# A change to a kernel

A Trainium2 kernel in Tile. Each change is traced through the code before it is run; then its result is given, and at the end why.

## The inputs

From the reference program:

~~~python
D_MODEL = 1024
BATCH = 1
SEQ = 512
DEPTH = 1
D_MIX = D_MODEL
A_WIDTH = D_MIX // 4
A_GROUPS = 4
A_GROUP_DIM = A_WIDTH // A_GROUPS
A_CHUNK = 128
B_WIDTH = D_MIX // 4
B_EXPAND = 64
B_HEADS = B_WIDTH // B_EXPAND
B_KDIM = B_EXPAND
B_VDIM = B_WIDTH // B_HEADS
B_FDIM = B_HEADS * B_KDIM
B_CHUNK = 128
C_WIDTH = D_MIX - A_WIDTH - B_WIDTH
C_HEAD_DIM = 64
C_HEADS = C_WIDTH // C_HEAD_DIM
C_BLOCK = 128
COL_WIDTHS = (A_WIDTH, A_WIDTH, A_WIDTH,
              B_FDIM, B_FDIM, B_WIDTH, B_WIDTH,
              C_WIDTH, C_WIDTH, C_WIDTH, C_WIDTH, C_HEADS)
D_IN = 3 * A_WIDTH + 2 * B_FDIM + 2 * B_WIDTH + 4 * C_WIDTH + C_HEADS
NORM_EPS = 1e-6
F_FLOOR = 1e-30
DEPTH_2 = 2
N_MIXERS = 2
N_LAYERS_A = (DEPTH_2 + 1) // 2
N_LAYERS_B = DEPTH_2 // 2
D_FF = 2752
FFN_HALF = 0.5
ROPE_THETA = 500000.0
ROT_FRAC = 4
Q_BLOCK = 128
EPS = 1e-6
N_MOD = 9
A_HEADS = 16
A_HEAD_DIM = 64
A_KV_DIM = 64
IDX_HEADS = 8
IDX_DIM = 64
TOPK_MAX = 256
A_Q = A_HEADS * A_HEAD_DIM
def setup_inputs(seed=0):
    out = dict(first_inputs(seed))
    for name, value in second_inputs(seed + 1).items():
        if name != "x":
            out[name + "_2"] = value
    return out
def setup_inputs(seed=0):
    import zlib
    import numpy as np
    out = dict(_drawn_inputs(seed))
    spreads = {}
    factors = {'gmlp_ln_g': 6.423,
     'gmlp_ln_b': 28.315,
     'gmlp_b_s': 3.071,
     'hgrn_onorm_g': 3.442,
     'diff_lambda_2': 8.0,
     'diff_subln_2': 33.191}
    for name, (base, spread) in spreads.items():
        noise = np.random.default_rng([zlib.crc32(name.encode()), seed]).standard_normal(out[name].shape)
        drawn = base * np.exp(spread * noise) if base else spread * noise
        out[name] = __import__('jax').numpy.asarray(drawn.astype(out[name].dtype))
    for name, factor in factors.items():
        out[name] = (out[name] * factor).astype(out[name].dtype)
    return out
~~~

## The kernel

This version passes the check below. Parts that the changes do not touch are left out, as marked.

~~~python
import math
from contextlib import ExitStack
import numpy as np
import concourse.bass as bass
import concourse.tile as tile
from concourse import mybir
from concourse._compat import with_exitstack
from concourse.masks import make_identity
F32 = mybir.dt.float32
F32R = mybir.dt.float32r
I32 = mybir.dt.int32
AF = mybir.ActivationFunctionType
OP = mybir.AluOpType
AX = mybir.AxisListType
PSUM = bass.MemoryType.PSUM
DRAM = bass.MemoryType.DRAM
S = 512
NT = 4
D = 1024
KD = 8
DFF = 2752
EPS = 1e-6
BIG = 1.0e30
RAW = 2048
SPL = 1024
MAGIC = 0x5F3759DF
def dram(ap, offset, dims):
    return bass.AP(tensor=ap.tensor, offset=ap.offset + offset, ap=[list(d) for d in dims])
@with_exitstack
def tile_two_blocks(
    ctx: ExitStack,
    tc: tile.TileContext,
    x_in, norm_g, w_in, w_out, ln_g, ln_b, w_s, b_s, hgrn_lb, onorm_g, fox_b_f, final_g,
    c_in, positions, ada_w, ada_b, pre_norm, post_norm, ffn_gate, ffn_up, ffn_down,
    dsa_w_in, dsa_w_out, diff_w_in, diff_w_out, diff_lambda, diff_subln,
    out, stop=None,
):
    nc = tc.nc
    V, A, G, T, SY = nc.vector, nc.scalar, nc.gpsimd, nc.tensor, nc.sync
    consts = ctx.enter_context(tc.tile_pool(name="consts", bufs=1))
    xpool = ctx.enter_context(tc.tile_pool(name="xpool", bufs=1))
    hpool = ctx.enter_context(tc.tile_pool(name="hpool", bufs=1))
    rawp = ctx.enter_context(tc.tile_pool(name="rawp", bufs=3))
    splp = ctx.enter_context(tc.tile_pool(name="splp", bufs=3))
    work = ctx.enter_context(tc.tile_pool(name="work", bufs=2))
    small = ctx.enter_context(tc.tile_pool(name="small", bufs=4))
    modp = ctx.enter_context(tc.tile_pool(name="modp", bufs=2))
    psum = ctx.enter_context(tc.tile_pool(name="psum", bufs=1, space=PSUM))
    drp = ctx.enter_context(tc.tile_pool(name="drp", bufs=1, space=DRAM))
    BANKS = {"g": 4, "s": 2, "t": 1, "o": 1}
    def ps(tag, shape=(128, 512)):
        return psum.tile(list(shape), F32, name=f"ps_{tag}", bufs=BANKS[tag])
    x = xpool.tile([128, NT, D], F32, name="x0", tag="x")
    for i in range(NT):
        SY.dma_start(x[:, i, :], x_in[0, i * 128:(i + 1) * 128, :])
    ident = consts.tile([128, 128], F32, name="ident")
    make_identity(nc, ident)
    ones = consts.tile([128, 128], F32, name="ones")
    V.memset(ones, 1.0)
    def score_mask(pool):
        z = pool.tile([128, 512], F32, name="zmask")
        V.memset(z, 0.0)
        G.affine_select(z[:, 384:512], z[:, 384:512], pattern=[[-1, 128]], compare_op=OP.is_ge,
                        fill=BIG, base=0, channel_multiplier=1)
        return z
    vrow = work.tile([128, 3, 128], F32, name="w4")
    V.memset(vrow, 0.0)
# ... lines 68 to 71 left out
    for l in range(2):
        SY.dma_start(vrow[0:72, 1 + l, :], ada_b[l].rearrange("(k p) -> k p", p=128))
    vps = ps("t", [128, 3, 128])
    for l in range(3):
        T.transpose(vps[:, l, :], vrow[:, l, :], ident)
    vcol = consts.tile([128, 66], F32, name="vcol")
    V.tensor_copy(vcol, vps[:, 0, 0:66])
    bcol = consts.tile([128, 2, 72], F32, name="bcol")
    V.tensor_copy(bcol, vps[:, 1:3, 0:72])
    cond = consts.tile([128, KD], F32, name="cond")
    A.activation(cond, vcol[:, 8:16], AF.Silu)
    def rsqrt_(v, n):
        y = small.tile([128, n], F32, name=f"rs_y{n}")
        t = small.tile([128, n], F32, name=f"rs_t{n}")
        V.tensor_scalar(t.bitcast(I32), v.bitcast(I32), 1, None, op0=OP.arith_shift_right)
        V.tensor_scalar(y.bitcast(I32), t.bitcast(I32), -1, MAGIC, op0=OP.mult, op1=OP.add)
        for _ in range(3):
            V.tensor_tensor(t, y, y, op=OP.mult)
            V.scalar_tensor_tensor(t, t, -0.5, v, op0=OP.mult, op1=OP.mult)
            V.scalar_tensor_tensor(y, t, 1.5, y, op0=OP.add, op1=OP.mult)
        return y
    def rstd_of(ss, n, dim):
        v = small.tile([128, n], F32, name=f"rs_v{n}")
        V.tensor_scalar(v, ss, 1.0 / dim, EPS, op0=OP.mult, op1=OP.add)
        return rsqrt_(v, n)
    def raw_load(src_ap, a, b):
        r = rawp.tile([128, RAW], F32, name="raw")
        rv = r[:, :a * b].rearrange("p (a b) -> p a b", a=a)
        SY.dma_start(rv, src_ap)
        return rv
    def split(view, a, b):
        h = splp.tile([128, SPL], F32R, name="w_hi")
        l = splp.tile([128, SPL], F32R, name="w_lo")
        hv = h[:, :a * b].rearrange("p (a b) -> p a b", a=a)
        lv = l[:, :a * b].rearrange("p (a b) -> p a b", a=a)
        A.activation(hv, view, AF.Copy)
        V.tensor_tensor(lv, view, hv.bitcast(F32), op=OP.subtract)
        return hv, lv
    def slab(w2d, k0, nk, e0, ne):
        e = w2d.shape[-1]
        return dram(w2d, k0 * 128 * e + e0, [[e, 128], [128 * e, nk], [1, ne]])
    def new_h():
        hi = hpool.tile([128, KD, S], F32R, name="h_hi")
        lo = hpool.tile([128, KD, S], F32R, name="h_lo")
        return hi, lo
    def mm3(pt, wh, wl, xh, xl, first, last):
        T.matmul(pt, wh, xh, start=first, stop=False)
        T.matmul(pt, wh, xl, start=False, stop=False)
        T.matmul(pt, wl, xh, start=False, stop=last)
    def proj_t(w2d, e0, ne, h, evac):
        hh, hl = h
        et = 0
        for c0 in range(0, ne, 256):
            n = min(256, ne - c0)
            rv = raw_load(slab(w2d, 0, KD, e0 + c0, n), KD, n)
            for t0 in range(0, n, 128):
                m = min(128, n - t0)
                wh, wl = split(rv[:, :, t0:t0 + m], KD, m)
                pt = ps("g")
                for k in range(KD):
# ... lines 132 to 135 left out
    def proj_n(segs, n, h, evac, kt=KD):
        hh, hl = h
        pts = [ps("g") for _ in range(NT)]
        kr, ks = RAW // n, SPL // n
        for r0 in range(0, kt, kr):
            rk = min(kr, kt - r0)
            r = rawp.tile([128, RAW], F32, name="raw")
            rv = r[:, :rk * n].rearrange("p (a b) -> p a b", a=rk)
            o = 0
            for (w2d, e0, ne) in segs:
                SY.dma_start(rv[:, :, o:o + ne], slab(w2d, r0, rk, e0, ne))
                o += ne
            for s0 in range(0, rk, ks):
                sk = min(ks, rk - s0)
                wh, wl = split(rv[:, s0:s0 + sk, :], sk, n)
                for j in range(sk):
                    k = r0 + s0 + j
                    for i in range(NT):
                        tk = slice(i * 128, (i + 1) * 128)
                        p = pts[i][:, :n]
                        T.matmul(p, hh[:, k, tk], wh[:, j, :], start=k == 0, stop=False)
# ... lines 157 to 162 left out
    def run_bg(n=1):
        for _ in range(n):
            if bg:
                bg.pop(0)()
    mods = {}
    def gemv(layer, c0):
        rv = raw_load(slab(ada_w[layer], 0, KD, c0, 256), KD, 256)
        acc = rv[:, 0, :]
        V.tensor_scalar(acc, acc, cond[:, 0:1], None, op0=OP.mult)
        for k in range(1, KD):
            V.scalar_tensor_tensor(acc, rv[:, k, :], cond[:, k:k + 1], acc, op0=OP.mult, op1=OP.add)
        return acc
    def mod_scale_shift(layer, sub):
        m = mods.setdefault((layer, sub), {})
        def task(kind, qt):
            def go():
                if qt == 0:
                    m[kind] = modp.tile([128, KD], F32, name=f"mod{kind}")
                acc = gemv(layer, (3 * sub + kind) * D + qt * 256)
                dst = m[kind][:, qt * 2:qt * 2 + 2]
                pt = ps("t", [128, 2, 128])
                for j in range(2):
                    T.transpose(pt[:, j, :], acc[:, j * 128:(j + 1) * 128], ident)
                V.tensor_reduce(dst, pt, axis=AX.X, op=OP.add)
                o = (3 * sub + kind) * 8 + qt * 2
                V.tensor_tensor(dst, dst, bcol[:, layer, o:o + 2], op=OP.add)
                if kind == 1:
                    o = 16 + (layer * 3 + sub) * 8 + qt * 2
                    V.scalar_tensor_tensor(dst, dst, 1.0, vcol[:, o:o + 2], op0=OP.add, op1=OP.mult)
            return go
        return [task(kind, qt) for kind in range(2) for qt in range(4)]
    def mod_gate(layer, sub):
        m = mods.setdefault((layer, sub), {})
        def task(qt):
            def go():
                if qt == 0:
                    m["g"] = modp.tile([128, D], F32, name="gp", bufs=1)
                    r = rawp.tile([128, RAW], F32, name="raw")
                    SY.dma_start(r[:, 0:D], dram(ada_b, (layer * 9 + 3 * sub + 2) * D, [[0, 128], [1, D]]))
                    SY.dma_start(r[:, D:2 * D], dram(post_norm, (layer * 3 + sub) * D, [[0, 128], [1, D]]))
                    V.tensor_copy(m["g"], r[:, 0:D])
                    m["post"] = r[:, D:2 * D]
                acc = gemv(layer, (3 * sub + 2) * D + qt * 256)
                pt = ps("t", [128, 256])
                T.matmul(pt, ones, acc, start=True, stop=True)
                c = slice(qt * 256, (qt + 1) * 256)
                gv = m["g"][:, c]
                V.tensor_tensor(gv, pt, gv, op=OP.add)
                V.scalar_tensor_tensor(gv, gv, 1.0 if sub == 1 else 0.5, m["post"][:, c], op0=OP.mult, op1=OP.mult)
            return go
        return [task(qt) for qt in range(4)]
    class Norm:
        def __init__(self, scale, shift):
            self.scale, self.shift = scale, shift
            self.h = None
            self.xn = {}
        def tok(self, i, xn=None):
            ss = small.tile([128, 1], F32, name="ss_x")
            if xn is None:
                xn = work.tile([128, D], F32, name="w4")
            A.activation(xn, x[:, i, :], AF.Square, accum_out=ss)
            r = rstd_of(ss, 1, D)
            V.tensor_scalar(xn, x[:, i, :], r, None, op0=OP.mult)
            if self.h is None:
                self.h = new_h()
            hh, hl = self.h
            for b in range(2):
                pt = ps("to"[b], [128, 4, 128])
                for j in range(4):
                    k = b * 4 + j
                    T.transpose(pt[:, j, :], xn[:, k * 128:(k + 1) * 128], ident)
                for j in range(4):
                    k = b * 4 + j
                    if self.shift is None:
                        V.tensor_scalar(pt[:, j, :], pt[:, j, :], self.scale[:, k:k + 1], None, op0=OP.mult)
                    else:
                        V.tensor_scalar(pt[:, j, :], pt[:, j, :], self.scale[:, k:k + 1],
                                        self.shift[:, k:k + 1], op0=OP.mult, op1=OP.add)
                split_to(hh, hl, (slice(None), slice(b * 4, b * 4 + 4), slice(i * 128, (i + 1) * 128)), pt)
    def split_to(hh, hl, sl, src, copy_eng=None):
        A.activation(hh[sl], src, AF.Copy)
        V.tensor_tensor(hl[sl], src, hh[sl].bitcast(F32), op=OP.subtract)
    def residual_post(i, pa, pb, g):
        ss = small.tile([128, 2], F32, name="ss_y")
        j = work.tile([128, D], F32, name="w4")
        A.activation(j[:, :512], pa, AF.Square, accum_out=ss[:, 0:1])
        A.activation(j[:, 512:], pb, AF.Square, accum_out=ss[:, 1:2])
        s1 = small.tile([128, 1], F32, name="ss_1")
        V.tensor_tensor(s1, ss[:, 0:1], ss[:, 1:2], op=OP.add)
        r = rstd_of(s1, 1, D)
        for hf, p in ((0, pa), (1, pb)):
            c = slice(hf * 512, (hf + 1) * 512)
            V.scalar_tensor_tensor(p, p, r, g[:, c], op0=OP.mult, op1=OP.mult)
            V.tensor_tensor(x[:, i, c], p, x[:, i, c], op=OP.add)
        return j
    def out_proj(w2d, lhs, done, tail):
        rows = w2d.shape[0]
        kt = (rows + 127) // 128
        accs = [[ps(a), ps(b)] for a, b in ("to", "gg", "gg", "ss")]
        def block(i, k, half, wh, wl):
            xh, xl = lhs(k, i)
            for hf in range(2):
                c = slice(hf * 512, (hf + 1) * 512)
                p = accs[i][hf]
                T.matmul(p, xh, wh[:, c], start=k == 0, stop=False)
                if half:
                    T.matmul(p, xl, wl[0:64, c], start=False, stop=k == kt - 1)
                else:
                    T.matmul(p, xh, wl[:, c], start=False, stop=False)
                    T.matmul(p, xl, wh[:, c], start=False, stop=k == kt - 1)
        held = []
        k = 0
        while k < kt:
            half = rows - k * 128 < 128
            nk = 2 if rows - k * 128 >= 256 else 1
            r = rawp.tile([128, RAW], F32, name="raw")
            rv = r[:, :nk * D].rearrange("p (a b) -> p a b", a=nk)
            if half:
                SY.dma_start(rv[0:64, 0, :], w2d[k * 128:k * 128 + 64, :])
                SY.dma_start(rv[64:128, 0, :], w2d[k * 128:k * 128 + 64, :])
            else:
                SY.dma_start(rv, slab(w2d, k, nk, 0, D))
            for j in range(nk):
                wh, wl = split(rv[:, j:j + 1, :], 1, D)
                wh, wl = wh[:, 0, :], wl[:, 0, :]
                if k + j >= kt - tail:
                    held.append((k + j, half, wh, wl))
                else:
                    for i in range(NT):
                        block(i, k + j, half, wh, wl)
            k += nk
        for i in range(NT):
            for (kk, half, wh, wl) in held:
                block(i, kk, half, wh, wl)
            done(i, accs[i][0], accs[i][1])
    W0 = w_in[0]
    bg += mod_scale_shift(0, 0)
# ... lines 300 to 303 left out
    with tc.tile_pool(name="b1", bufs=1) as b1, tc.tile_pool(name="b1w", bufs=2) as b1w:
        zmask = score_mask(b1)
        bfb = b1.tile([128, 8], F32, name="bfb")
        SY.dma_start(bfb, dram(fox_b_f, 0, [[0, 128], [1, 8]]))
        qkT = xpool.tile([128, 8, S], F32, name="qkT", tag="x")
        qT, kT = qkT[:, 0:4, :], qkT[:, 4:8, :]
        proj_t(W0, 1792, 512, h, lambda e, p: A.activation(qT[:, e, :], p, AF.Copy, scale=-0.125))
        proj_t(W0, 2304, 512, h, lambda e, p: A.activation(kT[:, e, :], p, AF.Copy))
        vg = b1.tile([128, NT, 256], F32, name="vg")
        lf = b1.tile([128, NT, 8], F32, name="lf")
        def ev_avfl(i, p):
            A.activation(vg[:, i, :], p[:, 0:256], AF.Gelu_apprx_tanh)
            V.tensor_tensor(lf[:, i, :], p[:, 256:264], bfb, op=OP.add)
        proj_n([(W0, 256, 256), (W0, 3840, 8)], 264, h, ev_avfl)
        vF = b1.tile([128, NT, 512], F32, name="vF", tag="t3")
        proj_n([(W0, 2816, 512)], 512, h, lambda i, p: A.activation(vF[:, i, :], p, AF.Copy))
        az = b1.tile([128, NT, 8], F32, name="az")
        V.tensor_scalar(az, lf, -1.0, None, op0=OP.mult)
        V.tensor_tensor(az, az, lf, op=OP.min)
        A.activation(az, az, AF.Exp)
        A.activation(az, az, AF.Ln, bias=1.0)
        V.tensor_scalar(lf, lf, 0.0, None, op0=OP.min)
        V.tensor_tensor(lf, az, lf, op=OP.subtract)
        nlT = b1w.tile([8, S], F32, name="nlT", tag="s_sb", bufs=4)
        pt = ps("t", [8, S])
# ... lines 329 to 331 left out
        ncT = b1w.tile([8, S], F32, name="ncT", tag="s_sb", bufs=4)
        one8 = b1w.tile([8, S], F32, name="one8", tag="s_sb", bufs=4)
        V.memset(one8, 1.0)
        V.tensor_tensor_scan(ncT, one8, nlT, 0.0, op0=OP.mult, op1=OP.add)
        cq = b1.tile([128, NT, 8], F32, name="cq")
        pt = ps("t", [128, NT, 8])
# ... lines 338 to 340 left out
        c_dr = drp.tile([8, S], F32, name="c_dr")
        pcT = b1w.tile([8, S], F32, name="pcT", tag="s_sb", bufs=4)
        V.tensor_scalar(pcT, ncT, -1.0, None, op0=OP.mult)
        SY.dma_start(c_dr, pcT)
        yc = b1.tile([128, 4, S], F32, name="yc")
        for hd in range(8):
            pr, off = hd // 2, (hd % 2) * 64
            rows = slice(off, off + 64)
            ckb = b1w.tile([128, S], F32, name="ckb", bufs=1)
            cap = c_dr[hd:hd + 1, :]
            SY.dma_start(ckb, dram(cap, 0, [[0, 128], [1, S]]))
            ckd = b1w.tile([128, NT, 128], F32, name="ckd", bufs=1)
            G.tensor_tensor(ckd, ckb.rearrange("p (a b) -> p a b", a=NT),
                            zmask[:, None, 384:512].to_broadcast([128, NT, 128]), op=OP.add)
            PT = b1w.tile([128, NT, S], F32, name="PT", bufs=2)
            for qb in range(NT):
# ... lines 357 to 359 left out
                s = b1w.tile([128, S], F32, name="s_sb", bufs=4)
                mn = small.tile([128, 2], F32, name="mn")
# ... lines 362 to 367 left out
                mx = small.tile([128, 2], F32, name="mx")
                V.tensor_scalar(mx[:, 0:1], m, -1.0, cq[:, qb, hd:hd + 1], op0=OP.mult, op1=OP.add)
                V.tensor_scalar(mx[:, 1:2], mx[:, 0:1], -1.0, cq[:, qb, hd:hd + 1], op0=OP.mult, op1=OP.add)
                sm = small.tile([128, 2], F32, name="sm")
# ... lines 372 to 385 left out
        qH = b1.tile([128, 2, S], F32, name="qH")
        proj_t(W0, 768, 256, h, lambda e, p: A.activation(qH[:, e, :], p, AF.Silu))
        fz = b1.tile([128, 2, S], F32, name="fz")
        kH = b1.tile([128, 2, S], F32, name="kH")
        def ev_f(e, p):
            A.activation(fz[:, e, :], p, AF.Sigmoid)
            A.activation(kH[:, e, :], p, AF.Sigmoid, scale=-1.0)
        proj_t(W0, 1024, 256, h, ev_f)
        vH = b1.tile([128, NT, 256], F32, name="vH")
        proj_n([(W0, 1280, 256)], 256, h, lambda i, p: V.tensor_copy(vH[:, i, :], p))
        lbc = b1.tile([128, 2], F32, name="lbc")
        lbm = b1.tile([128, 2], F32, name="lbm")
# ... lines 398 to 400 left out
        V.tensor_tensor(lbc, lbc, lbm, op=OP.mult)
        V.tensor_tensor(lbc, lbc, lbc, op=OP.subtract)
        V.tensor_scalar(lbc, lbc, 0.0, 1.0 - 1e-6, op0=OP.max, op1=OP.min)
        V.tensor_scalar(lbm, lbc, -1.0, 1.0, op0=OP.mult, op1=OP.add)
        lmask = b1.tile([128, 8, 128], F32, name="lmask")
        it = b1w.tile([128, 128], I32, name="it", bufs=1)
        is_ = b1w.tile([128, 128], I32, name="is_", bufs=1)
        G.iota(it, pattern=[[1, 128]], base=0, channel_multiplier=0)
        G.iota(is_, pattern=[[0, 128]], base=0, channel_multiplier=1)
        V.tensor_tensor(is_, is_, it, op=OP.bitwise_xor)
        xf = b1w.tile([128, 128], F32, name="xf", bufs=1)
# ... lines 412 to 418 left out
        ob = b1.tile([128, 2, S], F32, name="ob")
        for pr in range(2):
# ... lines 421 to 426 left out
            hw = b1.tile([128, 4, S], F32, name="hw", tag="t3")
            b = hw[:, 0, :]
            levs = xpool.tile([128, 8, S], F32, name="levs", tag="x")
# ... lines 430 to 451 left out
            dec = b1w.tile([128, NT], F32, name="dec")
# ... lines 453 to 468 left out
            for n in range(NT):
                c = slice(n * 128, (n + 1) * 128)
                At = []
                for hh_ in range(2):
                    rows = slice(hh_ * 64, hh_ * 64 + 64)
                    tmp = b1w.tile([128, 8, 128], F32, name="tmp", tag="PT")
# ... lines 475 to 481 left out
                    at = b1w.tile([128, 128], F32, name="at", bufs=3)
# ... lines 483 to 497 left out
        bd = b1.tile([128, 128], F32, name="bd")
# ... lines 499 to 501 left out
        og = b1.tile([128, 1], F32, name="og")
        SY.dma_start(og[0:64, :], onorm_g.rearrange("a p -> p a"))
        SY.dma_start(og[64:128, :], onorm_g.rearrange("a p -> p a"))
        for pr in range(2):
            sq = b1w.tile([128, S], F32, name="s_sb", bufs=4)
# ... lines 507 to 509 left out
            v = b1w.tile([128, S], F32, name="s_sb", bufs=4)
# ... lines 511 to 514 left out
        gT = b1.tile([128, 2, S], F32, name="gT")
        proj_t(W0, 0, 256, h, lambda e, p: A.activation(gT[:, e, :], p, AF.Gelu_apprx_tanh))
        lng = b1.tile([128, 256], F32, name="lng", tag="t1a")
        lnb = b1.tile([128, 256], F32, name="lnb", tag="t1b")
        SY.dma_start(lng, dram(ln_g, 0, [[0, 128], [1, 256]]))
        SY.dma_start(lnb, dram(ln_b, 0, [[0, 128], [1, 256]]))
        bsb = b1.tile([128, 2, 128], F32, name="bsb")
        for j in range(2):
            for o in range(2):
                SY.dma_start(bsb[o * 64:(o + 1) * 64, j, :], dram(b_s, (2 * j + o) * 128, [[0, 64], [1, 128]]))
        vgr = vg.rearrange("p n (g c) -> p (n g) c", g=4)
        mu = b1.tile([128, 16], F32, name="mu")
        V.tensor_reduce(mu, vgr, axis=AX.X, op=OP.add)
        V.tensor_scalar(mu, mu, 1.0 / 64, None, op0=OP.mult)
        V.tensor_tensor(vgr, vgr, mu[:, :, None].to_broadcast([128, 16, 64]), op=OP.subtract)
        sqv = work.tile([128, 16, 64], F32, name="w4")
        A.activation(sqv, vgr, AF.Square)
        V.tensor_reduce(mu, sqv, axis=AX.X, op=OP.add)
        rs = rstd_of(mu, 16, 64)
        V.tensor_tensor(vgr, vgr, rs[:, :, None].to_broadcast([128, 16, 64]), op=OP.mult)
        V.tensor_tensor(vg, vg, lng[:, None, :].to_broadcast([128, NT, 256]), op=OP.mult)
        V.tensor_tensor(vg, vg, lnb[:, None, :].to_broadcast([128, NT, 256]), op=OP.add)
        ws = b1w.tile([128, 4, 128], F32, name="ws", tag="s_sb", bufs=4)
# ... lines 538 to 543 left out
        wT = b1w.tile([128, 4, 128], F32, name="wT", tag="s_sb", bufs=4)
        A.activation(wT, wps, AF.Copy)
        ya = b1.tile([128, 2, S], F32, name="ya")
        for j in range(2):
# ... lines 548 to 555 left out
            V.tensor_tensor(ya[:, j, :], ya[:, j, :], gT[:, j, :], op=OP.mult)
        yh, yl = new_h()
        def gate(e, p):
            src = ya[:, e, :] if e < 2 else ob[:, e - 2, :] if e < 4 else yc[:, e - 4, :]
            z = b1w.tile([128, S], F32, name="s_sb", bufs=4)
            A.activation(z, p, AF.Silu)
            V.tensor_tensor(z, z, src, op=OP.mult)
            split_to(yh, yl, (slice(None), e, slice(None)), z)
        proj_t(W0, 512, 256, h, gate)
        proj_t(W0, 1536, 256, h, lambda e, p: gate(2 + e, p))
        proj_t(W0, 3328, 512, h, lambda e, p: gate(4 + e, p))
        run_bg(99)
        x = xpool.tile([128, NT, D], F32, name="x", tag="x")
        for i in range(NT):
            SY.dma_start(x[:, i, :], x_in[0, i * 128:(i + 1) * 128, :])
        fg = b1w.tile([128, D], F32, name="fg", tag="PT")
        SY.dma_start(fg, dram(final_g, 0, [[0, 128], [1, D]]))
        nxt = Norm(mods[0, 0][1], mods[0, 0][0])
        def done1(i, pa, pb):
            for hf, p in ((0, pa), (1, pb)):
                c = slice(hf * 512, (hf + 1) * 512)
                V.tensor_tensor(x[:, i, c], p, x[:, i, c], op=OP.add)
            ss = small.tile([128, 1], F32, name="ss_x")
            j = work.tile([128, D], F32, name="w4")
            A.activation(j, x[:, i, :], AF.Square, accum_out=ss)
            r = rstd_of(ss, 1, D)
            V.scalar_tensor_tensor(x[:, i, :], x[:, i, :], r, fg, op0=OP.mult, op1=OP.mult)
            nxt.tok(i, j)
        out_proj(w_out[0], lambda k, i: (yh[:, k, i * 128:(i + 1) * 128], yl[:, k, i * 128:(i + 1) * 128]),
                 done1, 3)
    def finish():
        for i in range(NT):
            SY.dma_start(out[0, i * 128:(i + 1) * 128, :], x[:, i, :])
    if stop == "b1":
        return finish()
    def ffn(layer, which, nxt_fn, bgt):
        nonlocal nxt
        hh, hl = nxt.h
        bg.extend(bgt)
        wg, wu, wd = ffn_gate[layer, which], ffn_up[layer, which], ffn_down[layer, which]
        with tc.tile_pool(name="act", bufs=1) as actp:
            ah = actp.tile([128, 22, S], F32R, name="ah")
            al = actp.tile([128, 21, S], F32R, name="al")
            def glu(f, pg, pu):
                m = 128 if f < 21 else 64
                w = work.tile([128, S], F32, name="w2")
                A.activation(w[:m], pg, AF.Silu)
                V.tensor_tensor(pu, pu, w[:m], op=OP.mult)
                lo = al[:, f, :] if f < 21 else ah[64:128, f, :]
                A.activation(ah[:m, f, :], pu, AF.Copy)
                V.tensor_tensor(lo, pu, ah[:m, f, :].bitcast(F32), op=OP.subtract)
            def gemm(rv, t0):
                wh, wl = split(rv[:, :, t0:t0 + 128], KD, 128)
                pt = ps("g")
                for k in range(KD):
                    mm3(pt, wh[:, k, :], wl[:, k, :], hh[:, k, :], hl[:, k, :], k == 0, k == KD - 1)
                return pt
            for f0 in range(0, 20, 2):
                c0 = f0 * 128
                rg = raw_load(slab(wg, 0, KD, c0, 256), KD, 256)
                ru = raw_load(slab(wu, 0, KD, c0, 256), KD, 256)
                for t in range(2):
                    pg = gemm(rg, t * 128)
                    pu = gemm(ru, t * 128)
                    glu(f0 + t, pg, pu)
                run_bg(2)
            r = rawp.tile([128, RAW], F32, name="raw")
            rg = r.rearrange("p (a b) -> p a b", a=KD)
            SY.dma_start(rg[:, :, 0:192], slab(wg, 0, KD, 2560, 192))
            SY.dma_start(rg[:, :, 192:256], slab(wu, 0, KD, 2688, 64))
            ru = raw_load(slab(wu, 0, KD, 2560, 128), KD, 128)
            pg = gemm(rg, 0)
            pu = gemm(ru, 0)
            glu(20, pg, pu)
            pt = gemm(rg, 128)
            glu(21, pt[0:64], pt[64:128])
            run_bg(99)
            nxt = nxt_fn()
            g = mods[layer, 0 if which == 0 else 2]["g"]
            def lhs(f, i):
                t = slice(i * 128, (i + 1) * 128)
                return ah[:, f, t], al[:, f, t] if f < 21 else ah[0:64, f, t]
            def done(i, pa, pb):
                j = residual_post(i, pa, pb, g)
                if nxt is not None:
                    nxt.tok(i, j)
                else:
                    SY.dma_start(out[0, i * 128:(i + 1) * 128, :], x[:, i, :])
            out_proj(wd, lhs, done, 3)
    def norm_of(layer, sub):
        return lambda: Norm(mods[layer, sub][1], mods[layer, sub][0])
    ffn(0, 0, norm_of(0, 1), mod_gate(0, 0) + mod_scale_shift(0, 1))
    if stop == "f1":
        return finish()
    cs = consts.tile([128, NT, 16], F32, name="cs")
    sn = consts.tile([128, NT, 16], F32, name="sn")
    def rope_tables():
        pi = small.tile([128, NT], I32, name="pi", bufs=1)
        SY.dma_start(pi, positions.rearrange("a (n p) -> p (a n)", p=128), allow_slow_non_contiguous=True)
        pf = small.tile([128, NT], F32, name="pf", bufs=1)
        V.tensor_copy(pf, pi)
        ang = small.tile([128, NT, 8], F32, name="ang", bufs=1)
        k = small.tile([128, NT, 8], F32, name="ang_k", bufs=1)
# ... lines 659 to 663 left out
        V.tensor_scalar(k, k, rnd, None, op0=OP.subtract)
# ... lines 665 to 675 left out
        V.tensor_tensor(ang, ang, k, op=OP.max)
# ... lines 677 to 679 left out
    def rope(pool, t, i, nh):
        a = pool.tile([128, nh, 16], F32, name="rp_a", bufs=2)
        b = pool.tile([128, nh, 16], F32, name="rp_b", bufs=2)
        c16 = cs[:, i:i + 1, :].to_broadcast([128, nh, 16])
        s0 = sn[:, i:i + 1, 0:8].to_broadcast([128, nh, 8])
        s1 = sn[:, i:i + 1, 8:16].to_broadcast([128, nh, 8])
        V.tensor_tensor(a, t[:, :, 0:16], c16, op=OP.mult)
        V.tensor_tensor(b[:, :, 0:8], t[:, :, 8:16], s0, op=OP.mult)
        V.tensor_tensor(b[:, :, 8:16], t[:, :, 0:8], s1, op=OP.mult)
        V.tensor_tensor(t[:, :, 0:16], a, b, op=OP.add)
    rope_tables()
    def dsa(bgt, nxt_fn):
        nonlocal nxt
        h = nxt.h
        W = dsa_w_in[0]
        bg.extend(bgt)
        with tc.tile_pool(name="ds", bufs=1) as dp, tc.tile_pool(name="dsw", bufs=2) as dw:
            zmask = score_mask(dp)
            onesw = dp.tile([128, S], F32, name="onesw")
            V.memset(onesw, 1.0)
            idn = dp.tile([128, NT, 584], F32, name="idn", tag="t1")
            for c in range(2):
                proj_n([(W, 1152 + 292 * c, 292)], 292, h,
                       lambda i, p, c=c: A.activation(idn[:, i, 292 * c:292 * (c + 1)], p, AF.Copy))
            qiT = dw.tile([128, 4, S], F32, name="qiT", tag="PT")
            kiT = dp.tile([128, S], F32, name="kiT")
            wi = dp.tile([128, NT, 8], F32, name="wi")
            V.tensor_scalar(wi, idn[:, :, 576:584], 8.0 ** -0.5 * 64.0 ** -0.5, None, op0=OP.mult)
            kps = ps("o")
            for i in range(NT):
                iv = idn[:, i, 0:576].rearrange("p (h d) -> p h d", d=64)
                rope(dw, iv, i, 9)
                ki2 = dw.tile([128, 2, 64], F32, name="k2")
# ... lines 713 to 720 left out
            nmask = dp.tile([128, 3, S], F32, name="nmask")
            for qb in range(1, NT):
                n = (qb + 1) * 128
                sc = dw.tile([128, S], F32, name="sc")
                for hd in range(8):
# ... lines 726 to 728 left out
                    rl = dw.tile([128, S], F32, name="rl", tag="s_sb", bufs=4)
# ... lines 730 to 737 left out
                wk = dw.tile([128, S], F32, name="wk")
                m8 = small.tile([128, 8], F32, name="m8")
# ... lines 740 to 746 left out
                ab = dw.tile([128, S], F32, name="ab", bufs=1)
                eq = dw.tile([128, S], F32, name="eq", bufs=1)
                cnt = small.tile([128, 2], F32, name="cnt")
# ... lines 750 to 757 left out
            qn = dp.tile([128, NT, 1152], F32, name="qn")
            for c in range(3):
                proj_n([(W, 384 * c, 384)], 384, h,
                       lambda i, p, c=c: A.activation(qn[:, i, 384 * c:384 * (c + 1)], p, AF.Copy))
            qT = dp.tile([128, 8, S], F32, name="qT", tag="t1")
            kT = dp.tile([128, S], F32, name="kT")
            kps = ps("o")
            for i in range(NT):
                qv = qn[:, i, 0:1088].rearrange("p (h d) -> p h d", d=64)
                rope(dw, qv, i, 17)
                k2 = dw.tile([128, 2, 64], F32, name="k2")
                G.tensor_copy(k2, qv[:, 16:17, :].to_broadcast([128, 2, 64]))
                T.transpose(kps[:, i * 128:(i + 1) * 128], k2.rearrange("p a b -> p (a b)"), ident)
                for b in range(2):
                    pt = ps("t", [128, 4, 128])
                    for j in range(4):
                        T.transpose(pt[:, j, :], qn[:, i, (b * 4 + j) * 128:(b * 4 + j + 1) * 128], ident)
                    A.activation(qT[:, b * 4:b * 4 + 4, i * 128:(i + 1) * 128], pt, AF.Copy, scale=-0.125)
            V.tensor_copy(kT, kps)
            yh, yl = new_h()
            for qb in range(NT):
                n = (qb + 1) * 128
                msk = zmask[:, 384:512] if qb == 0 else nmask[:, qb - 1, :n]
                for g8 in range(2):
                    op_ = ps("o", [128, 4, 128])
                    for par in range(2):
                        rows = slice(par * 64, par * 64 + 64)
                        PT = dw.tile([128, NT, 4, 128], F32, name="PT")
                        for j in range(4):
# ... lines 787 to 789 left out
                            s = dw.tile([128, S], F32, name="s_sb", bufs=4)
                            mn = small.tile([128, 1], F32, name="mn1")
                            V.tensor_tensor_reduce(s[:, :n], sp[:, :n], msk, 1.0, 3.0e38, op0=OP.add, op1=OP.min,
                                                   accum_out=mn)
                            sm = small.tile([128, 2], F32, name="sm")
                            A.activation(s[:, :n], s[:, :n], AF.Exp, bias=mn, scale=-1.0, accum_out=sm[:, 0:1])
                            V.reciprocal(sm[:, 1:2], sm[:, 0:1])
                            G.tensor_scalar(s[:, :n], s[:, :n], sm[:, 1:2], None, op0=OP.mult)
# ... lines 798 to 800 left out
                            if j % 2:
                                A.activation(PT[:, :qb + 1, j, :], pt[:, :qb + 1, :], AF.Copy)
                            else:
                                V.tensor_copy(PT[:, :qb + 1, j, :], pt[:, :qb + 1, :])
                        for kb in range(qb + 1):
                            T.matmul(op_[rows], qn[:, kb, 1088:1152], PT[:, kb, :, :], start=kb == 0, stop=kb == qb)
                    split_to(yh, yl, (slice(None), slice(g8 * 4, g8 * 4 + 4), slice(qb * 128, n)), op_)
            run_bg(99)
            nxt = nxt_fn()
            g = mods[0, 1]["g"]
            def done(i, pa, pb):
                j = residual_post(i, pa, pb, g)
                nxt.tok(i, j)
            out_proj(dsa_w_out[0],
                     lambda k, i: (yh[:, k, i * 128:(i + 1) * 128], yl[:, k, i * 128:(i + 1) * 128]), done, 3)
    dsa(mod_gate(0, 1) + mod_scale_shift(0, 2), norm_of(0, 2))
    if stop == "dsa":
        return finish()
    ffn(0, 1, norm_of(1, 0), mod_gate(0, 2) + mod_scale_shift(1, 0))
    if stop == "f2":
        return finish()
    ffn(1, 0, norm_of(1, 1), mod_gate(1, 0) + mod_scale_shift(1, 1))
    if stop == "f3":
        return finish()
    def diff(bgt, nxt_fn):
        nonlocal nxt
        h = nxt.h
        W = diff_w_in[0]
        bg.extend(bgt)
        lam_init = 0.8 - 0.6 * math.exp(-0.3 * 1)
        with tc.tile_pool(name="df", bufs=1) as dp, tc.tile_pool(name="dfw", bufs=2) as dw:
            zmask = score_mask(dp)
            lam = dp.tile([128, 4, 64], F32, name="lam")
            SY.dma_start(lam, dram(diff_lambda, 0, [[0, 128], [64, 4], [1, 64]]))
            lv = dp.tile([128, 4], F32, name="lv")
            V.tensor_tensor(lam[:, 0, :], lam[:, 0, :], lam[:, 1, :], op=OP.mult)
# ... lines 837 to 841 left out
            sub = dp.tile([128, 128], F32, name="sub")
            SY.dma_start(sub, dram(diff_subln, 0, [[0, 128], [1, 128]]))
            V.tensor_scalar(sub, sub, 1.0 - lam_init, None, op0=OP.mult)
            qT = dp.tile([128, 8, S], F32, name="qT")
            kT = dp.tile([128, 8, S], F32, name="kT")
            vN = dp.tile([128, NT, D], F32, name="vN")
            for dst, base, scl in ((qT, 0, -0.125), (kT, 1024, 1.0)):
                for c in range(2):
                    nat = dw.tile([128, NT, 512], F32, name="nat")
                    def ev(i, p, nat=nat, dst=dst, c=c, scl=scl):
                        A.activation(nat[:, i, :], p, AF.Copy)
                        rope(dw, nat[:, i, :].rearrange("p (h d) -> p h d", d=64), i, 8)
                        pt = ps("t", [128, 4, 128])
                        for j in range(4):
                            T.transpose(pt[:, j, :], nat[:, i, j * 128:(j + 1) * 128], ident)
                        A.activation(dst[:, c * 4:c * 4 + 4, i * 128:(i + 1) * 128], pt, AF.Copy, scale=scl)
                    proj_n([(W, base + 512 * c, 512)], 512, h, ev)
            for c in range(2):
                proj_n([(W, 2048 + 512 * c, 512)], 512, h,
                       lambda i, p, c=c: V.tensor_copy(vN[:, i, 512 * c:512 * (c + 1)], p))
            yh, yl = new_h()
            for qb in range(NT):
                n = (qb + 1) * 128
                msk = zmask[:, 384 - qb * 128:512]
                for hg in range(2):
                    op_ = ps("o", [128, 4, 128])
                    for j in range(4):
                        hd = hg * 4 + j
                        rows = slice((hd % 2) * 64, (hd % 2) * 64 + 64)
                        sm = small.tile([128, 4], F32, name="sm4")
                        es = []
                        for c in range(2):
# ... lines 874 to 876 left out
                            s = dw.tile([128, S], F32, name="s_sb", bufs=4)
                            mn = small.tile([128, 1], F32, name="mn1")
                            V.tensor_tensor_reduce(s[:, :n], sp[:, :n], msk, 1.0, 3.0e38, op0=OP.add, op1=OP.min,
                                                   accum_out=mn)
                            A.activation(s[:, :n], s[:, :n], AF.Exp, bias=mn, scale=-1.0, accum_out=sm[:, c:c + 1])
                            es.append(s)
                        V.reciprocal(sm[:, 2:4], sm[:, 0:2])
# ... lines 884 to 890 left out
                        AT = dw.tile([128, NT, 128], F32, name="AT")
# ... lines 892 to 895 left out
                    sq = dw.tile([128, 4, 128], F32, name="sq")
                    A.activation(sq, op_, AF.Square)
                    ss = small.tile([128, 4], F32, name="ss4")
                    V.tensor_reduce(ss, sq, axis=AX.X, op=OP.add)
                    r = rstd_of(ss, 4, 128)
                    on = dw.tile([128, 4, 128], F32, name="on")
                    V.tensor_tensor(on, op_, r[:, :, None].to_broadcast([128, 4, 128]), op=OP.mult)
                    G.tensor_tensor(on, on, sub[:, None, :].to_broadcast([128, 4, 128]), op=OP.mult)
                    pt = ps("t", [128, 4, 128])
                    for j in range(4):
                        T.transpose(pt[:, j, :], on[:, j, :], ident)
                    split_to(yh, yl, (slice(None), slice(hg * 4, hg * 4 + 4), slice(qb * 128, n)), pt)
            run_bg(99)
            nxt = nxt_fn()
            g = mods[1, 1]["g"]
            def done(i, pa, pb):
                j = residual_post(i, pa, pb, g)
                nxt.tok(i, j)
            out_proj(diff_w_out[0],
                     lambda k, i: (yh[:, k, i * 128:(i + 1) * 128], yl[:, k, i * 128:(i + 1) * 128]), done, 3)
    diff(mod_gate(1, 1) + mod_scale_shift(1, 2), norm_of(1, 2))
    if stop == "diff":
        return finish()
    ffn(1, 1, lambda: None, mod_gate(1, 2))
_INS = ['x', 'norm_g', 'w_in', 'w_out', 'gmlp_ln_g', 'gmlp_ln_b', 'gmlp_w_s', 'gmlp_b_s', 'hgrn_lb',
        'hgrn_onorm_g', 'fox_b_f', 'final_norm_g', 'c_2', 'positions_2', 'ada_w_2', 'ada_b_2', 'pre_norm_2',
        'post_norm_2', 'ffn_w_gate_2', 'ffn_w_up_2', 'ffn_w_down_2', 'dsa_w_in_2', 'dsa_w_out_2', 'diff_w_in_2',
        'diff_w_out_2', 'diff_lambda_2', 'diff_subln_2']
_OUTS = [((1, 512, 1024), 'float32')]
def kernel(**inputs):
# ... lines 926 to 929 left out
    for name in _INS:
        a = np.ascontiguousarray(inputs[name])
        arrays[f"in_{name}_dram"] = a
        args.append(nc.dram_tensor(f"in_{name}_dram", a.shape, mybir.dt.from_np(a.dtype), kind="ExternalInput").ap())
    for i, (shape, dtype) in enumerate(_OUTS):
        dt = mybir.dt.from_np(np.dtype(dtype))
        args.append(nc.dram_tensor(f"out_{i}_dram", shape, dt, kind="ExternalOutput").ap())
    with tile.TileContext(nc) as tc:
        tile_two_blocks(tc, *args)
    r = run_bass_kernel_spmd(nc, [arrays], core_ids=[0])
    return r.results[0]["out_0_dram"]
~~~

## The check

Each version is built for the chip and then run in the instruction-level simulator with its race detector on. The run must end, and the outputs must be finite and agree with the reference within bounds. A version can fail by a data race, a semaphore race, a deadlock, NaN or inf, wrong values, a read of memory that it has not written, or a refusal by the build. The simulator fills memory that was never written with NaN and refuses most reads of bytes that still belong to an earlier tile. Tile gives a tile its slot at its first write; tiles of one tag take their slots in the order in which the code first writes them, while other ready work may be reordered; a deadlock over slots is found when the kernel is built. The race detector takes semaphore waits and drains, with what follows from them, as order. Queue order serves between TensorE's matmuls and transposes, except in the row-tile case below; on another engine it does not order a compute instruction's write after an earlier compute instruction's read, whatever the distance. It also counts as data races, when nothing orders them, two engines on one PSUM bank and 32-partition quadrant, reads included; two matmuls from different row tiles of one tiling mode into one bank and quadrant; and two Pool instructions in which different Q7 cores both read or both write the same 16 partitions, the cores being counted from each operand's start partition. A wait on an engine's compute instruction covers its earlier compute instructions. Most reads of SBUF or PSUM bytes last written under another tensor's name are refused, padding included.

## Change 1, to the kernel above

~~~diff
--- before.py
+++ after.py
@@ -40,8 +40,8 @@
     consts = ctx.enter_context(tc.tile_pool(name="consts", bufs=1))
     xpool = ctx.enter_context(tc.tile_pool(name="xpool", bufs=1))
     hpool = ctx.enter_context(tc.tile_pool(name="hpool", bufs=1))
-    rawp = ctx.enter_context(tc.tile_pool(name="rawp", bufs=3))
-    splp = ctx.enter_context(tc.tile_pool(name="splp", bufs=3))
+    rawp = ctx.enter_context(tc.tile_pool(name="rawp", bufs=2))
+    splp = ctx.enter_context(tc.tile_pool(name="splp", bufs=4))
     work = ctx.enter_context(tc.tile_pool(name="work", bufs=2))
     small = ctx.enter_context(tc.tile_pool(name="small", bufs=4))
     modp = ctx.enter_context(tc.tile_pool(name="modp", bufs=2))
@@ -80,20 +80,30 @@
     V.tensor_copy(bcol, vps[:, 1:3, 0:72])
     cond = consts.tile([128, KD], F32, name="cond")
     A.activation(cond, vcol[:, 8:16], AF.Silu)
-    def rsqrt_(v, n):
-        y = small.tile([128, n], F32, name=f"rs_y{n}")
-        t = small.tile([128, n], F32, name=f"rs_t{n}")
+    def guess(v, y, t):
         V.tensor_scalar(t.bitcast(I32), v.bitcast(I32), 1, None, op0=OP.arith_shift_right)
         V.tensor_scalar(y.bitcast(I32), t.bitcast(I32), -1, MAGIC, op0=OP.mult, op1=OP.add)
+    def rsqrt_m8(v):
+        y = small.tile([128, 1], F32, name="r1_y")
+        t = small.tile([128, 4], F32, name="r1_t")
+        guess(v, y, t[:, 0:1])
+        V.tensor_scalar(t[:, 1:2], v, 0.25, None, op0=OP.mult)
+        V.tensor_scalar(t[:, 2:3], v, 0.0625, None, op0=OP.mult)
+        for w in (v, t[:, 1:2], t[:, 2:3]):
+            V.scalar_tensor_tensor(t[:, 3:4], y, w, y, op0=OP.mult, op1=OP.mult)
+            V.scalar_tensor_tensor(y, t[:, 3:4], -3.0, y, op0=OP.add, op1=OP.mult)
+        return y
+    def rstd_of(ss, n, dim):
+        v = small.tile([128, n], F32, name=f"rs_v{n}", bufs=2)
+        y = small.tile([128, n], F32, name=f"rs_y{n}", bufs=2)
+        t = small.tile([128, n], F32, name=f"rs_t{n}", bufs=2)
+        V.tensor_scalar(v, ss, 1.0 / dim, EPS, op0=OP.mult, op1=OP.add)
+        guess(v, y, t)
         for _ in range(3):
             V.tensor_tensor(t, y, y, op=OP.mult)
             V.scalar_tensor_tensor(t, t, -0.5, v, op0=OP.mult, op1=OP.mult)
             V.scalar_tensor_tensor(y, t, 1.5, y, op0=OP.add, op1=OP.mult)
         return y
-    def rstd_of(ss, n, dim):
-        v = small.tile([128, n], F32, name=f"rs_v{n}")
-        V.tensor_scalar(v, ss, 1.0 / dim, EPS, op0=OP.mult, op1=OP.add)
-        return rsqrt_(v, n)
     def raw_load(src_ap, a, b):
         r = rawp.tile([128, RAW], F32, name="raw")
         rv = r[:, :a * b].rearrange("p (a b) -> p a b", a=a)
@@ -208,7 +218,7 @@
                 c = slice(qt * 256, (qt + 1) * 256)
                 gv = m["g"][:, c]
                 V.tensor_tensor(gv, pt, gv, op=OP.add)
-                V.scalar_tensor_tensor(gv, gv, 1.0 if sub == 1 else 0.5, m["post"][:, c], op0=OP.mult, op1=OP.mult)
+                V.scalar_tensor_tensor(gv, gv, -0.125 if sub == 1 else -0.0625, m["post"][:, c], op0=OP.mult, op1=OP.mult)
             return go
         return [task(qt) for qt in range(4)]
     class Norm:
@@ -221,8 +231,9 @@
             if xn is None:
                 xn = work.tile([128, D], F32, name="w4")
             A.activation(xn, x[:, i, :], AF.Square, accum_out=ss)
-            r = rstd_of(ss, 1, D)
-            V.tensor_scalar(xn, x[:, i, :], r, None, op0=OP.mult)
+            V.tensor_scalar(ss, ss, 1.0 / D, EPS, op0=OP.mult, op1=OP.add)
+            r = rsqrt_m8(ss)
+            V.tensor_scalar(xn, x[:, i, :], r, -0.125, op0=OP.mult, op1=OP.mult)
             if self.h is None:
                 self.h = new_h()
             hh, hl = self.h
@@ -233,11 +244,8 @@
                     T.transpose(pt[:, j, :], xn[:, k * 128:(k + 1) * 128], ident)
                 for j in range(4):
                     k = b * 4 + j
-                    if self.shift is None:
-                        V.tensor_scalar(pt[:, j, :], pt[:, j, :], self.scale[:, k:k + 1], None, op0=OP.mult)
-                    else:
-                        V.tensor_scalar(pt[:, j, :], pt[:, j, :], self.scale[:, k:k + 1],
-                                        self.shift[:, k:k + 1], op0=OP.mult, op1=OP.add)
+                    A.activation(pt[:, j, :], pt[:, j, :], AF.Identity, scale=self.scale[:, k:k + 1],
+                                 bias=0.0 if self.shift is None else self.shift[:, k:k + 1])
                 split_to(hh, hl, (slice(None), slice(b * 4, b * 4 + 4), slice(i * 128, (i + 1) * 128)), pt)
     def split_to(hh, hl, sl, src, copy_eng=None):
         A.activation(hh[sl], src, AF.Copy)
@@ -247,9 +255,10 @@
         j = work.tile([128, D], F32, name="w4")
         A.activation(j[:, :512], pa, AF.Square, accum_out=ss[:, 0:1])
         A.activation(j[:, 512:], pb, AF.Square, accum_out=ss[:, 1:2])
-        s1 = small.tile([128, 1], F32, name="ss_1")
-        V.tensor_tensor(s1, ss[:, 0:1], ss[:, 1:2], op=OP.add)
-        r = rstd_of(s1, 1, D)
+        v = small.tile([128, 2], F32, name="v_y")
+        V.tensor_scalar(v[:, 0:1], ss[:, 0:1], 1.0 / D, EPS, op0=OP.mult, op1=OP.add)
+        V.scalar_tensor_tensor(v[:, 1:2], ss[:, 1:2], 1.0 / D, v[:, 0:1], op0=OP.mult, op1=OP.add)
+        r = rsqrt_m8(v[:, 1:2])
         for hf, p in ((0, pa), (1, pb)):
             c = slice(hf * 512, (hf + 1) * 512)
             V.scalar_tensor_tensor(p, p, r, g[:, c], op0=OP.mult, op1=OP.mult)
@@ -578,11 +587,13 @@
             ss = small.tile([128, 1], F32, name="ss_x")
             j = work.tile([128, D], F32, name="w4")
             A.activation(j, x[:, i, :], AF.Square, accum_out=ss)
-            r = rstd_of(ss, 1, D)
-            V.scalar_tensor_tensor(x[:, i, :], x[:, i, :], r, fg, op0=OP.mult, op1=OP.mult)
+            V.tensor_scalar(ss, ss, 1.0 / D, EPS, op0=OP.mult, op1=OP.add)
+            r = rsqrt_m8(ss)
+            V.tensor_scalar(x[:, i, :], x[:, i, :], r, -0.125, op0=OP.mult, op1=OP.mult)
+            V.tensor_tensor(x[:, i, :], x[:, i, :], fg, op=OP.mult)
             nxt.tok(i, j)
         out_proj(w_out[0], lambda k, i: (yh[:, k, i * 128:(i + 1) * 128], yl[:, k, i * 128:(i + 1) * 128]),
-                 done1, 3)
+                 done1, 4)
     def finish():
         for i in range(NT):
             SY.dma_start(out[0, i * 128:(i + 1) * 128, :], x[:, i, :])
@@ -641,7 +652,7 @@
                     nxt.tok(i, j)
                 else:
                     SY.dma_start(out[0, i * 128:(i + 1) * 128, :], x[:, i, :])
-            out_proj(wd, lhs, done, 3)
+            out_proj(wd, lhs, done, 4)
     def norm_of(layer, sub):
         return lambda: Norm(mods[layer, sub][1], mods[layer, sub][0])
     ffn(0, 0, norm_of(0, 1), mod_gate(0, 0) + mod_scale_shift(0, 1))
@@ -812,7 +823,7 @@
                 j = residual_post(i, pa, pb, g)
                 nxt.tok(i, j)
             out_proj(dsa_w_out[0],
-                     lambda k, i: (yh[:, k, i * 128:(i + 1) * 128], yl[:, k, i * 128:(i + 1) * 128]), done, 3)
+                     lambda k, i: (yh[:, k, i * 128:(i + 1) * 128], yl[:, k, i * 128:(i + 1) * 128]), done, 4)
     dsa(mod_gate(0, 1) + mod_scale_shift(0, 2), norm_of(0, 2))
     if stop == "dsa":
         return finish()
@@ -912,7 +923,7 @@
                 j = residual_post(i, pa, pb, g)
                 nxt.tok(i, j)
             out_proj(diff_w_out[0],
-                     lambda k, i: (yh[:, k, i * 128:(i + 1) * 128], yl[:, k, i * 128:(i + 1) * 128]), done, 3)
+                     lambda k, i: (yh[:, k, i * 128:(i + 1) * 128], yl[:, k, i * 128:(i + 1) * 128]), done, 4)
     diff(mod_gate(1, 1) + mod_scale_shift(1, 2), norm_of(1, 2))
     if stop == "diff":
         return finish()
~~~

### Trace

1. Hunks, in the diff's order.
- `rawp` bufs 3→2, tag `raw`; `splp` bufs 3→4, tags `w_hi`, `w_lo`.
- `guess`, `rsqrt_m8` new (tags `r1_y`, `r1_t`); `rstd_of` absorbs `rsqrt_`, its tags at `bufs=2`.
- `mod_gate`: constants 1.0/0.5 → -0.125/-0.0625.
- `Norm.tok`: `ss` scaled in place, `rsqrt_m8`, factor -0.125.
- `Norm.tok`: scale and shift on PSUM `pt` (tags `t`, `o`) move from VectorE to ScalarE `AF.Identity`.
- `residual_post`: tag `v_y`, `rsqrt_m8`.
- `done1`: `rsqrt_m8`, -0.125, separate multiply by `fg`.
- `out_proj` `tail` 3→4 at four call sites.

2. SBUF space. `raw` is 2048 × 4 B = 8 KiB: 24 → 16 KiB. `w_hi` and `w_lo` are 4 KiB each: 24 → 32 KiB. The net is zero; the new small tags hold at most 16 B per partition before padding.

3. Does `rsqrt_m8` converge, and to what? One pass gives t3 = y·w·y and y' = (t3 − 3)·y. A Newton step is N(y) = y(3 − v·y²)/2.
- Pass 1, w = v: y1 = −2·N(y0) = −2·n1.
- Pass 2, w = v/4: t3 = 4·n1²·v/4 = v·n1²; y2 = (v·n1² − 3)(−2·n1) = 4·n2.
- Pass 3, w = v/16: t3 = 16·n2²·v/16; y3 = (v·n2² − 3)(4·n2) = −8·n3.

With v = 1, y0 ≈ 0.966: y1 ≈ −1.9966, y2 ≈ 4.0, y3 ≈ −8.0. The result is −8·rsqrt(v). Columns 0 to 3 of `t` are each written before they are read, and `w` is a [128, 1] fp32 pointer scalar.

4. Does every caller cancel the −8? `tok` and `done1` multiply by `r` then -0.125. `residual_post` multiplies by `r` and `g`; `g` now carries 1.0/−8 = −0.125 for `sub == 1` and 0.5/−8 = −0.0625 otherwise. Its variance is `v[:, 1:2]` = ss1/D + (ss0/D + EPS), equal to the former value. The callers left on `rstd_of` (n = 16, n = 4) get plain rsqrt, and each result is read before the next call, so two slots serve. The arithmetic is preserved.

5. The ScalarE activation on `pt`. ScalarE reads and writes PSUM in fp32; the Trainium skill, "ScalarE: Activation LUTs", gives func(scale·in + bias) with per-partition pointer scale and bias, and lists identity in every table set. The order on the bank is TensorE transposes, four activations, `A.activation(hh[sl], src, AF.Copy)`, then the VectorE subtract, which reads `hh[sl]` and so waits on that copy and the earlier ScalarE work. No two engines are left unordered on the bank.

6. `tail` 4 against four `splp` slots. For `w_out[0]`, kt = 8: k = 0..3 run at once, k = 4..7 are held, four tiles per tag in four slots. For `wd`, rows = 2752, kt = 22: k = 0..18 in pairs, k = 20 single (192 rows left), k = 21 half; held are 18, 19, 20, 21. While they are held, `done` runs `residual_post` and `nxt.tok`, neither of which calls `split`, and `run_bg(99)` has emptied `bg` earlier. The count fits exactly. PSUM: `accs[0]` sits in `t` and `o`, and `tok(0)` takes `ps("t")`, `ps("o")` only after `done` has made its last reads of `pa`, `pb`.

7. `raw` with two slots: which tiles live long? In `out_proj`, `proj_n` and `gemv` a raw tile is read out by its `split` or its transposes, independent of later raw tiles. The ffn loop needs `rg` and `ru` together, since `gemm(ru, 0)` and `gemm(rg, 128)` both follow; two slots carry that pair alone. In `mod_gate`, task qt = 0 loads `r`, and `m["post"] = r[:, D:2 * D]` is a view of it, read as `m["post"][:, c]` by all four tasks. That tile holds a slot from task 0 to the last instruction of task 3.

8. The first `ffn(0, 0, ..., mod_gate(0, 0) + mod_scale_shift(0, 1))` by hand. `bg` is empty after `run_bg(99)` in the first block, then becomes gate tasks 0..3 and eight scale/shift tasks. Raw tiles in code order:
- f0 = 0: rg0, ru0. Both are released after their second splits.
- `run_bg(2)`: task 0 writes `r` (slot A) and gemv tile a0 (slot B). Task 1 writes a1, slot B once a0 is released after `T.matmul(pt, ones, acc, ...)`.
- f0 = 2: rg1 takes slot B after a1. ru1 needs a slot.
- `run_bg(2)`: tasks 2 and 3, with gemv tiles a2, a3.

Can slot A free for ru1? `r` is read by task 3 against `gv`, which depends on a3's matmul. a2 and a3 are `raw` tiles written after ru1 in the code, so they are first written after ru1. Slot A cannot free before ru1.

9. Can slot B free instead? rg1 is released once `split(rv[:, :, 0:128])` and `split(rv[:, :, 128:256])` have both read it. Other ready work may be reordered, so the question is whether the second split can pass `gemm(ru, 0)`. Code order of splits at f0 = 2: (rg1, 0), (ru1, 0), (rg1, 128), (ru1, 128). Each makes a `w_hi` and a `w_lo` tile. Tiles of one tag are first written in code order, so `w_hi` of (rg1, 128) follows `w_hi` of (ru1, 0). That write is `A.activation(hv, view, AF.Copy)` with `view` inside ru1, which needs ru1's DMA. The extra `splp` slot does not alter that order.

The cycle: ru1's load needs a slot; slot B needs split (rg1, 128); that needs split (ru1, 0); that needs ru1's load. Slot A is closed by step 8. With bufs = 3 the tiles `r`, rg1, ru1 fitted exactly, which agrees with the passing constant. With two they cannot, on any schedule.

10. Earlier places. In the first block `bg` holds only `mod_scale_shift(0, 0)` tasks, whose raw tiles end within the task. The tails of `proj_t` and `proj_n` and lines 300 to 303 are left out, so their `run_bg` calls cannot be followed; the finding does not rest on them. The same pattern recurs in `ffn(0, 1)`, `ffn(1, 0)` and `ffn(1, 1)`, each with `mod_gate` tasks first in the list.

11. Weighing. Steps 2 to 6 close: values, the PSUM activation, space and the held splits. Steps 8 and 9 give a slot cycle on tag `raw` at the second trip of the first `ffn`, certain from printed lines and found when the kernel is built, before any simulation. No earlier refusal follows from the printed operands. The forecast is a deadlock over slots.

Verdict before the run: it deadlocks (chance of passing: 4 in 100).

### Result

The version deadlocked.

~~~text
DeadlockException: Deadlock detected!
Tile raw_3358 (needed by I-3359, InstDMACopy from kernel.py::110) is waiting for a slot of tag 'raw' (without tag= or offset=, a tile's tag is its name) of pool 'rawp' (bufs=2); all of that tag's slots are held by raw_3324, raw_3356.
If the tiles on a line above must be live at the same time, raise bufs= for their tag or give some of them another tag.
  line 948, in kernel: with tile.TileContext(nc) as tc:
~~~

## Trying a fix

Steps 8 and 9 found this fault. In the message, `raw_3358` is ru1, whose load is I-3359; `raw_3356` is rg1 and `raw_3324` the gate's `r`, kept by `m["post"]`. With `bufs=2`, each gate task must load and finish its own quarter rows.

~~~diff
--- before.py
+++ after.py
@@ -208,9 +208,7 @@
                 if qt == 0:
                     m["g"] = modp.tile([128, D], F32, name="gp", bufs=1)
-                    r = rawp.tile([128, RAW], F32, name="raw")
-                    SY.dma_start(r[:, 0:D], dram(ada_b, (layer * 9 + 3 * sub + 2) * D, [[0, 128], [1, D]]))
-                    SY.dma_start(r[:, D:2 * D], dram(post_norm, (layer * 3 + sub) * D, [[0, 128], [1, D]]))
-                    V.tensor_copy(m["g"], r[:, 0:D])
-                    m["post"] = r[:, D:2 * D]
+                r = rawp.tile([128, RAW], F32, name="raw")
+                SY.dma_start(r[:, 0:256], dram(ada_b, (layer * 9 + 3 * sub + 2) * D + qt * 256, [[0, 128], [1, 256]]))
+                SY.dma_start(r[:, 256:512], dram(post_norm, (layer * 3 + sub) * D + qt * 256, [[0, 128], [1, 256]]))
                 acc = gemv(layer, (3 * sub + 2) * D + qt * 256)
                 pt = ps("t", [128, 256])
@@ -218,6 +216,6 @@
                 c = slice(qt * 256, (qt + 1) * 256)
                 gv = m["g"][:, c]
-                V.tensor_tensor(gv, pt, gv, op=OP.add)
-                V.scalar_tensor_tensor(gv, gv, -0.125 if sub == 1 else -0.0625, m["post"][:, c], op0=OP.mult, op1=OP.mult)
+                V.tensor_tensor(gv, pt, r[:, 0:256], op=OP.add)
+                V.scalar_tensor_tensor(gv, gv, -0.125 if sub == 1 else -0.0625, r[:, 256:512], op0=OP.mult, op1=OP.mult)
             return go
         return [task(qt) for qt in range(4)]
~~~

Each gate task now holds only `r` and its gemv tile, exactly two `raw` slots, and its own last instructions free both before rg1 and ru1 need them. All four quarters of `gp` are still written, with the same values, and no space is added. The remaining risk is a left-out `run_bg` placed while another `raw` tile is live, though that tile's splits need no later `raw`, or a fault the deadlock hid in the new arithmetic or the held splits. Chance of passing: 87 in 100.

The patched version passed the check.

The run confirms that the slot cycle is gone and that the patched version passes; it was not run on a chip. The patch cures the fault for the check and keeps the whole change, giving up one pair of full-row loads for four pairs of quarter loads. The cause's "must load and finish" is too strong: with two slots, running all four gate tasks at the first `run_bg` of the `ffn` would also let `r` go before rg1 and ru1 and so break this cycle. No other printed task keeps a `raw` view.

## Why change 1 failed

The deciding rule comes from the check's description: tiles of one tag are first written in code order. It holds for `raw` and for `w_hi` alike, so neither a later `gemv` tile nor the second split of `rg` can pass the load of `ru`. The same lines stand in the original kernel, where the third `raw` slot protected them.

On a chip. The build stops while the instructions are being ordered, so no program exists and nothing reaches a chip.

The trace in hindsight. Steps 8 and 9 decided it, and they hold: both ways to a free `raw` slot are closed at trip `f0 = 2` of the first `ffn`. Step 10 left the unprinted `run_bg` calls unfollowed; the passing run shows that, with `mod_gate` patched, nothing in the unprinted lines deadlocks with two slots. Step 7's list of readers leaves out the matmul with `ones` that reads a gate's gemv tile; step 8 names it. The patched version alters only `mod_gate`, so its pass supports steps 2 to 6 in the simulator: space, `rsqrt_m8`, the `AF.Identity` activation on `pt`, and `tail` 4 in four `splp` slots. No run tested these hunks one by one. The trace named no second fault, and none showed.

To carry over. When a pool's `bufs` is cut, list every tile of the tag that outlives the code that loads it, views kept for deferred tasks included, and add it to the tiles a loop trip needs live together. Test each way out of the wait against the code order of first writes in every tag involved.
